# A change to a kernel

A Trainium2 kernel in raw Bass. Each change is traced through the code before it is run; then its result is given, and at the end why.

## The inputs

From the reference program:

~~~python
D_MODEL = 1024
BATCH = 1
SEQ = 128
DEPTH = 1
DEC_BATCH = 1
DEC_SEQ = 512
PAST_LEN = 128
F32 = jnp.float32
GRID_W = 64
EPS = 1e-6
FNET_W = 256
FNET_GROUPS = 4
LRU_W = 256
LRU_BLOCKS = 4
LRU_CONV = 4
LRU_C = 8.0
SC_W = 256
SC_CONV = 3
MLA_HEADS = 8
Q_LORA = 384
KV_LORA = 256
NOPE = 64
ROPE = 32
V_DIM = 64
QK_DIM = NOPE + ROPE
MLA_OUT = MLA_HEADS * V_DIM
N_FREQ = ROPE // 4
ROPE_BASE = 10000.0
ATTN_SCALE = QK_DIM ** -0.5
Q_BLOCK = 128
N_BRANCH = 4
IN_WIDTHS = (FNET_W, LRU_W, LRU_W, SC_W, SC_W, SC_W, Q_LORA, KV_LORA, ROPE)
D_IN = FNET_W + 2 * LRU_W + 3 * SC_W + Q_LORA + KV_LORA + ROPE
N_GROUPS = 4
EXP_PER_GROUP = 8
N_EXPERTS = N_GROUPS * EXP_PER_GROUP
TOP_K = 2
D_EXPERT = 256
kernel_name = 'hybrid_diffusion_prefix_trunk_step'
~~~

The reference program's inputs, by name, type and shape:

~~~text
x_prompt: float32 [1, 128, 1024]
x_sample: float32 [1, 512, 1024]
cache_ckv: float32 [1, 1, 128, 256]
cache_krope: float32 [1, 1, 128, 32]
state_rglru: float32 [1, 1, 2, 256]
c: float32 [1, 1024]
c_ctx: float32 [1024]
norm1_g: float32 [1, 1024]
norm2_g: float32 [1, 1024]
w_ada: float32 [1, 1024, 6144]
b_ada: float32 [1, 6144]
w_in: float32 [1, 1024, 2208]
lru_conv: float32 [1, 4, 256]
lru_wa: float32 [1, 2, 4, 64, 64]
lru_ba: float32 [1, 2, 256]
lru_wx: float32 [1, 2, 4, 64, 64]
lru_bx: float32 [1, 2, 256]
lru_lam: float32 [1, 2, 256]
sc_conv: float32 [1, 3, 256]
g_qa: float32 [1, 384]
w_qb: float32 [1, 384, 8, 96]
g_kva: float32 [1, 256]
w_kvb: float32 [1, 256, 8, 128]
g_qn: float32 [1, 96]
g_kn: float32 [1, 96]
w_pf: float32 [1, 256, 1024]
w_pl: float32 [1, 256, 1024]
w_ps: float32 [1, 256, 1024]
w_pm: float32 [1, 512, 1024]
w_gate: float32 [1, 1024, 4096]
w_out: float32 [1, 1024, 1024]
w_gr: float32 [1, 1024, 4]
b_gr: float32 [1, 4]
w_er: float32 [1, 1024, 32]
b_er: float32 [1, 32]
w1: float32 [1, 32, 1024, 256]
w3: float32 [1, 32, 1024, 256]
w2: float32 [1, 32, 256, 1024]
~~~

## The kernel

This version passes the check below. Parts that the changes do not touch are left out, as marked.

~~~python
from contextlib import ExitStack
import numpy as np
import concourse.bass as bass
from concourse import mybir
P = 128
D = 1024
KD = D // P
NLAT = 512
NCTX = 128
NT = NLAT + NCTX
TT = NT // P
LT = NLAT // P
# ... lines 13 to 15 left out
H = 8
NOPE, ROPE, VD = 64, 32, 64
QK = NOPE + ROPE
# ... lines 19 to 21 left out
QKV = QL + KVL + ROPE
# ... lines 23 to 25 left out
ADA = 6 * D // P
# ... lines 27 to 45 left out
RING = 4096
EW = KD * 2 * FE + 2 * D
# ... lines 48 to 53 left out
def columns(parts):
    at, where = 0, {}
    for name, width in parts:
        where[name] = (at, at + width)
        at += width
    return where, at
# ... lines 60 to 65 left out
TINY, NTINY = columns([("ss1", TT), ("ss2", TT), ("ssq", 2 * TT), ("sskr", KT), ("rs", 16), ("mhalf", 10),
# ... lines 67 to 77 left out
FRONT += [("vk0", 2), ("vk1", 2), ("kt0", 1), ("vk2", 2), ("kt1", 1), ("vk3", 2), ("kt2", 1), ("vk4", 2), ("kt3", 1),
          ("vk5", 2), ("kt4", 1), ("q0", 1), ("kt5", 1), ("q1", 1), ("qt0", 1), ("q2", 1), ("qt1", 1), ("q3", 1),
          ("qt2", 1), ("q4", 1), ("qt3", 1), ("qt4", 1)]
JOB = {n: i for i, (n, _) in enumerate(FRONT)}
def filled_count(name):
    return JOB[name] + 1
def drained_count(n):
    return sum(d for i, (_, d) in enumerate(FRONT[:n + 1]) if i % 4 == n % 4)
# ... lines 86 to 93 stand in the diff
UNITS = [(2 * p + j, t) for p in range(H // 2) for t in range(TT) for j in range(2)]
PER_PAIR = 2 * TT
# ... lines 96 to 101 stand in the diff
        def sb(name, n, dt=F32):
            return ctx.enter_context(nc.sbuf_tensor(name, [P, n], dt))
        def sem(name):
            return ctx.enter_context(nc.semaphore(name))
        def view(t, at, *shape):
            v = t[:, at:at + int(np.prod(shape))]
            if len(shape) == 1:
                return v
            names = "abcd"[:len(shape)]
            return v.rearrange(f"p ({' '.join(names)}) -> p {' '.join(names)}",
                               **{x: s for x, s in zip(names[1:], shape[1:])})
        psum = ctx.enter_context(nc.psum_tensor("psum", [P, 4, 1024], F32))
        r_w = sb("r_w", 2 * RING)
        xg = view(r_w, EW, 2, D)
        r_h = sb("r_h", KD * NT)
        h1T = view(r_h, 0, KD, NT)
        x1 = view(r_h, 0, TT, D)
        r_a = sb("r_a", H * KEYS)
        xtok = view(r_a, 0, TT, D)
        kT = view(r_a, 0, H, KEYS)
        r_bv = sb("r_bv", KD * NT + 5 * QKV)
        r_b, r_v = r_bv[:, 0:KD * NT], r_bv[:, KD * NT:KD * NT + 5 * QKV]
        adarow = view(r_b, 0, 4 * D)
        qT = view(r_b, 0, H, NT)
        merged = view(r_b, 0, KD, NT)
        h2T = view(r_b, 0, KD, NT)
        y_sb = view(r_bv, EW, 2, D)
# ... lines 129 to 136 left out
        probT = [view(r, 0, 2, LT, NT) for r in (r_w, r_c)]
        probT_ctx = [view(r, PT, 2, NCTX) for r in (r_w, r_c)]
        inv_all = view(r_c, PT + 2 * NCTX, NT)
        r_t = sb("r_t", 2 * H * QK)
        r_sq = sqbuf = sb("sqbuf", H * QK)
        uf = view(r_t, 0, 2, NT)
        tokbuf = view(r_t, 0, 2, H, QK)
        hT = view(r_t, 0, 2, 2, P)
        part_hot = view(r_t, 0, 2 * TT, P)
        gate_e = view(r_t, 2 * FE, 2, FE)
        prob = [r_t[:, 0:NT], r_t[:, NT:2 * NT], r_sq[:, 0:NT]]
        x_hT_sb = view(r_t, 4 * FE, 2, C)
        x_gate = view(r_t, 4 * FE + 2 * C, FE)
        sqx = view(r_v, 0, D)
        qkv_tok = view(r_v, 0, TT, QKV)
        v_sb = view(r_v, 0, KT, H * VD)
        h2_early = view(r_v, 0, H2_EARLY, D)
# ... lines 154 to 161 left out
        r_ys = sb("r_ys", 6 * NT + 4 * D)
        wring = [r_w[:, 0:RING], r_w[:, RING:2 * RING], r_a[:, 0:RING], r_ys[:, 0:RING]]
        r_y, r_s = r_ys[:, 0:6 * NT], r_ys[:, 6 * NT:6 * NT + 4 * D]
        yf = view(r_y, 0, 2, NT)
        yl = view(r_y, 2 * NT, 2, NT)
        ys = view(r_y, 4 * NT, 2, NT)
# ... lines 168 to 178 stand in the diff
        lruw = view(r_lru, 0, 8, P)
        h2 = [h2_early[:, t, :] for t in range(H2_EARLY)] + [view(r_ckv, 0, D), view(r_lru, 0, D)]
        wexp = [r_a[:, 0:EW], r_c[:, 0:EW], r_w[:, 0:EW], r_ys[:, 0:EW]]
        x_wexp = r_bv[:, 0:EW]
        x_rows = r_ys[:, EW:EW + D]
        yab = [view(r_w, t * 2 * D, 2, D) for t in range(4)] + [view(r_a, 0, 2, D)]
        col_hot = view(r_ys, EW, 2 * TT, TCOLS, 3)
        xgT = [view(r_ckv, 0, KD, P), view(r_lru, 0, KD, P)]
        x_xgT = view(r_ckv, D, KD, C)
# ... lines 188 to 204 left out
        R = {}
        at = 0
        for n, w in (("lg", TT * LOGITS), ("e4", TT * NG), ("q4", TT * NG), ("og", TT * NG), ("mul", TT * NE),
                     ("ein", TT * NE8), ("q8", TT * NE8), ("o1", TT * NE8), ("o2", TT * NE8), ("m1", TT * NE),
                     ("m2", TT * NE), ("msum", (2 * TT + 1) * NE), ("pre", TT * NE), ("t3", TT * NE), ("gmax", TT),
                     ("gw", TT), ("mm", TT), ("v1", TT), ("v2", TT), ("ed", TT), ("mul2", 2 * TT * NE), ("sl", 2 * TT), ("part", 2 * TT), ("n", NE), ("ovn", NE),
                     ("incl", NE), ("db", NE), ("one", NE), ("cmp", XCH * NE), ("xe", XCH), ("ge", 2 * TT * (TCOLS + 1)), ("hot", 2 * TT * TCOLS)):
            R[n] = (at, at + w)
            at += w
        assert at <= 5 * QKV
        def r(name):
            return r_v[:, R[name][0]:R[name][1]]
# ... lines 217 to 224 left out
        def tiny(name, i=0, n=None):
            lo, hi = TINY[name]
            return tinys[:, lo + i:(lo + i + n) if n else hi]
# ... lines 228 to 240 left out
        rows_d = nc.dram_tensor("rows_scratch", [8, D], F32, kind="Internal").ap()
        h2_d = nc.dram_tensor("h2_scratch", [NT, D], F32, kind="Internal").ap()
        table_d = nc.dram_tensor("table_scratch", [2 * (TCOLS - PAIRS), C, 3], I32, kind="Internal").ap()
        y_d = nc.dram_tensor("y_scratch", [2 * NT, D], F32, kind="Internal").ap()
# ... lines 245 to 251 stand in the diff
        s_asum = sem("modulation_summed")
        s_scond = sem("scond_ready")
        s_aact = sem("early_act")
# ... lines 255 to 269 left out
        s_yl = sem("yl_ready")
# ... lines 271 to 286 left out
        s_pT = sem("probT_ready")
        s_V = sem("pv_filled")
        s_ri = sem("sum_inverted")
# ... lines 290 to 298 stand in the diff
        s_wo = sem("wout_filled")
        s_x1 = sem("x1_ready")
        s_sq2 = sem("x1_squares")
# ... lines 302 to 350 left out
        def take(eng, name):
            eng.wait_ge(filled, filled_count(name))
# ... lines 353 to 363 left out
                return copy(probT[p % 2][:, h % 2, t, :], psum[:, 2, 0:NT])
            return copy(probT_ctx[p % 2][:, h % 2, :], psum[:, 2, 0:NCTX])
        def ring_wait(eng, name):
# ... lines 367 to 372 stand in the diff
                    with eng.If(o * XBLOCK < n_x):
                        with eng.Fori(0, XBLOCK) as i:
                            with eng.If(o * XBLOCK + i < n_x):
# ... lines 376 to 378 left out
        def _(sp):
            def load(name, dst, src):
                sp.dma_start(dst, src).then_inc(loaded[name], 16)
            def ring_free(name):
                slot, i = USE[name]
                if i:
                    before = RING_USES[slot][i - 1]
                    sp.wait_ge(filled, filled_count(LAST_JOB.get(before, before.replace("ada", "ar"))))
            def ring(name, src):
                ring_free(name)
                slot, _ = USE[name]
                sp.dma_start(wring[slot][:, 0:src.shape[1]], src).then_inc(ring_loaded[slot], 16)
            x_dram = a["x"].rearrange("(t p) d -> p t d", p=P)
            sp.sem_inc(x_go, 1)
# ... lines 393 to 403 left out
            sp.wait_ge(filled, filled_count(f"xt{KD - 1}"))
# ... lines 405 to 415 left out
            for i in range(8, ADA_CHUNKS):
                ring(f"ada{i}", a["w_ada"][i])
            ring("qkvA", a["w_qkv"][0])
# ... lines 419 to 429 stand in the diff
            sp.dma_start(out["krope"], kr_tok[:, LT, :]).then_inc(s_out, 16)
# ... lines 431 to 441 stand in the diff
            def load_w2(e):
                sp.dma_start(wexp[e % 4][:, W13:EW], a["w_e"][e, :, W13:EW]).then_inc(w2_loaded[e % 4], 16)
# ... lines 444 to 457 stand in the diff
                load(n, dst, rows_d[2 * i:2 * i + 2, :].partition_broadcast(P))
            for t in range(TT):
                sp.wait_ge(s_h2, t + 1)
# ... lines 461 to 471 left out
            def load_chunk(x):
                sp.wait_ge(x_go, x + 1)
                sp.wait_ge(s_over, 32)
                e = sp.value_load(xinfo[0:1, bass.ds(x, 1)], min_val=0, max_val=NE - 1)
                sp.dma_start(xtab[0:C, :], table_d[bass.ds(x, 1), :, :].rearrange("a p k -> (a p) k")) \
                    .then_inc(x_idx, 16)
                sp.dma_start(x_wexp, a["w_e"][bass.ds(e, 1), :, :].rearrange("a p n -> (a p) n")).then_inc(x_w, 16)
# ... lines 479 to 500 left out
        def _(pe):
            mm, flip = nc.tensor.matmul, nc.tensor.transpose
# ... lines 503 to 507 left out
            def both(o, w, x, **flags):
                mm(o[:, 0:NLAT], w, x[:, 0:NLAT], **flags)
                return mm(o[:, NLAT:NT], w, x[:, NLAT:NT], **flags)
            def modulation(ch):
                w = ring_wait(pe, f"ada{ch}").rearrange("p (k n) -> p k n", k=KD)
                o = begin(f"ar{ch}")
                for kk in range(2):
                    for j in range(4):
                        ins = mm(o[32 * j:32 * (j + 1), 0:512], scond32[:, 2 * j + kk, :], w[:, 2 * j + kk, :],
                                 start=(kk == 0), stop=(kk == 1))
                ins.then_inc(filled, 1)
            def modulation_T(name, chunks):
                o = begin(name)
                wait_drained(pe, *[f"ar{ch}" for ch in chunks])
                for i, ch in enumerate(chunks):
                    for m in range(4):
                        at = ch % 8 * 512 + m * P
                        ins = flip(o[:, (4 * i + m) * P:(4 * i + m + 1) * P], adarow[:, at:at + P], ident)
                ins.then_inc(filled, 1)
            def tokens_T(k):
# ... lines 528 to 530 left out
                ins.then_inc(filled, 1)
# ... lines 532 to 546 left out
            def wide_z(name):
# ... lines 548 to 552 left out
                ins.then_inc(filled, 1)
            def lru_gates(d, j):
                for x in range(2):
# ... lines 556 to 558 left out
                    both(o, lruw[:, (d * 2 + x) * 2 + j, :], xc[:, j, :], start=True, stop=True).then_inc(filled, 1)
# ... lines 560 to 584 left out
            for t in range(TT):
# ... lines 586 to 589 left out
                ins.then_inc(filled, 1)
# ... lines 591 to 594 left out
            for j in range(2):
# ... lines 596 to 603 left out
                ins.then_inc(filled, 1)
            def qkv(t):
# ... lines 606 to 611 left out
                ins.then_inc(filled, 1)
            def latents_T(t):
# ... lines 614 to 617 left out
                ins.then_inc(filled, 1)
# ... lines 619 to 628 left out
            flip(o[0:8 * KD, 0:P], rowsrc.rearrange("p i k -> p (i k)"), ident).then_inc(filled, 1)
            def keys_values(t):
# ... lines 631 to 634 left out
                w = ring_wait(pe, "wkv")[:, 0:2 * D].rearrange("p (k n) -> p k n", k=2)
                for k in range(2):
                    for n in range(2):
                        ins = mm(o[:, n * 512:(n + 1) * 512], ckvT[:, k, t * P:(t + 1) * P],
                                 w[:, k, n * 512:(n + 1) * 512], start=(k == 0), stop=(k == 1))
                ins.then_inc(filled, 1)
            def queries(t):
                o = begin(f"q{t}")
                w = ring_wait(pe, "wq")[:, 0:3 * H * QK].rearrange("p (k n) -> p k n", k=3)
                for k in range(3):
                    x = qcT[:, k, t * P:(t + 1) * P]
                    mm(o[:, 0:512], x, w[:, k, 0:512], start=(k == 0), stop=(k == 2))
                    ins = mm(o[:, 512:H * QK], x, w[:, k, 512:H * QK], start=(k == 0), stop=(k == 2))
                ins.then_inc(filled, 1)
            def heads_T(name, n):
# ... lines 650 to 653 left out
                ins.then_inc(filled, 1)
# ... lines 655 to 663 left out
            heads_T("qt4", KT + TT - 1)
            for s in range(4):
                pe.wait_ge(drained[s], LAST_IN_SLOT[s])
            def scores(i):
# ... lines 668 to 671 left out
                if t < LT:
                    mm(o[:, 0:NLAT], q, kT[0:QK, h, 0:NLAT], start=True, stop=True)
                    ins = mm(o[:, NLAT:NT], q, kT[0:QK, h, NT:KEYS], start=True, stop=True)
                else:
                    ins = mm(o[:, 0:NCTX], q, kT[0:QK, h, NLAT:NT], start=True, stop=True)
# ... lines 677 to 687 left out
            def values(p):
# ... lines 689 to 691 left out
                for j, kt in enumerate((0, 1, 2, 3, 5)):
                    for i in range(2):
                        at = (2 * p + i) * VD
                        mm(psum[i * VD:(i + 1) * VD, 3, 0:NLAT], v_sb[:, kt, at:at + VD],
                           probT[p % 2][:, i, :, j * P:(j + 1) * P], start=(j == 0), stop=(j == LT))
                for i in range(2):
                    at = (2 * p + i) * VD
                    ins = mm(psum[i * VD:(i + 1) * VD, 3, NLAT:NT], v_sb[:, LT, at:at + VD], probT_ctx[p % 2][:, i, :],
                             start=True, stop=True)
                ins.then_inc(s_V, 1)
            def inverse(p, taken):
                pe.wait_ge(s_ri, p + 1)
                pe.wait_ge(s_pT, taken)
                for t in range(TT):
                    for i in range(2):
                        w = rinv[:, p % 2, t, i:i + 1].broadcast_to([P, VD])
                        ins = mm(psum[i * VD:(i + 1) * VD, 2, t * P:(t + 1) * P], w, ident, start=True, stop=True)
# ... lines 709 to 717 left out
                    inverse(i // PER_PAIR - 1, i + 1)
            values(H // 2 - 1)
            inverse(H // 2 - 1, len(UNITS))
            pe.wait_ge(s_oTd, 4)
# ... lines 722 to 742 stand in the diff
                    for n in range(2):
                        ins = mm(psum[:, t % 2, n * 512:(n + 1) * 512], merged[:, k, t * P:(t + 1) * P],
                                 w[:, (k % 4) * D + n * 512:(k % 4) * D + (n + 1) * 512],
# ... lines 746 to 758 left out
            def logits(t):
                pe.wait_ge(s_htd, t + 1)
                for k in range(KD):
# ... lines 762 to 769 stand in the diff
                    ins = output_half(t, half)
                    if half:
                        ins.then_inc(s_wo, 1)
# ... lines 773 to 786 left out
            for back in range(TT, -1, -1):
                ins = mm(psum[:, 1, 0:(TT + 1) * NE], ones[:, :] if back else tri,
# ... lines 789 to 791 left out
            for j in range(2 * TT):
                ins = mm(psum[:, 1, 512:512 + 3 * TCOLS], part_hot[:, j, :], col_hot[:, j].rearrange("p c k -> p (c k)"),
# ... lines 794 to 799 left out
            def hidden(halves):
                for k in range(KD):
                    for lo, w, xT in halves:
                        ins = mm(psum[lo:lo + C, 1, 0:2 * FE], xT[:, k, :], w[:, k * 2 * FE:(k + 1) * 2 * FE],
# ... lines 804 to 809 left out
            def project(halves, y):
                for n in range(2):
                    for f in range(2):
                        for lo, w, hid in halves:
                            at = W13 + f * D + n * 512
                            ins = mm(y[lo:lo + C, n * 512:(n + 1) * 512], hid[:, f, :], w[:, at:at + 512],
# ... lines 816 to 821 left out
            for p in range(PAIRS):
# ... lines 823 to 839 left out
                if p:
                    continue
# ... lines 842 to 857 left out
        def _(act):
            step = stepper(act, act_step)
            A = nc.scalar.activation
            act.wait_ge(loaded["cond"], 16)
            A(scond, cond, ACT.Tanh, scale=0.5).then_inc(s_aact, 1)
            act.wait_ge(s_lam, 1)
            A(tiny("lr"), tiny("lm"), ACT.Exp, scale=-1.0).then_inc(s_aact, 1)
            act.wait_ge(loaded["x0"], 16)
            for t in range(TT):
# ... lines 867 to 870 left out
                A(sqx, xtok[:, t, :], ACT.Square, scale=D ** -0.5, accum_out=tiny("ss1", t, 1)).then_inc(s_sq1, 1)
# ... lines 872 to 874 left out
            def modulate(k):
                o = take(act, f"xt{k}")
                A(h1T[:, k, 0:NLAT], o[:, 0:NLAT], ACT.Identity, bias=ada[:, k, 0:1], scale=mod1[:, k, 0:1])
                A(h1T[:, k, NLAT:NT], o[:, NLAT:NT], ACT.Identity, bias=ada[:, k, 1:2],
                  scale=mod1[:, k, 1:2]).then_inc(drain(f"xt{k}"), 1)
# ... lines 880 to 889 left out
            def copy_z(n):
                o = take(act, n)
                kind, j = n[:-1], int(n[-1])
                if kind == "xl":
                    A(xl_pad[:, j, XLAT:XLAT + NLAT], o[:, 0:NLAT], ACT.Copy)
                    A(xl_pad[:, j, XCTX:XCTX + NCTX], o[:, NLAT:NT], ACT.Copy).then_inc(drain(n), 1)
# ... lines 896 to 900 left out
            def lru_act(n):
# ... lines 902 to 908 left out
                A(lt[:, 1, :], o[:, 0:NT], ACT.Tanh, bias=tiny("hb", 4 + n, 1), scale=0.5) \
                    .then_inc(drain(f"l{d}{j}i"), 1)
                wait_drained(act, f"l{d}{j}r")
                step(A(lt[:, 2, :], lt[:, 0, :], ACT.Exp, bias=tiny("nsp4", n, 1), scale=tiny("nsp4", n, 1)))
                A(lt[:, 0, :], lt[:, 0, :], ACT.Tanh, bias=tiny("sp4", n, 1), scale=tiny("sp4", n, 1))
                A(lt[:, 3, :], lt[:, 2, :], ACT.Square).then_inc(s_lact, 1)
            def lru_root(n):
                act.wait_ge(s_ldve, 3 * n + 1)
                A(lt[:, 3, :], lt[:, 3, :], ACT.Sqrt, scale=0.25).then_inc(s_lact, 1)
# ... lines 918 to 933 left out
            for j in range(2):
                act.wait_ge(s_gpoly, j + 1)
                A(yf[:, j, :], yf[:, j, :], ACT.Tanh, scale=GELU_C).then_inc(s_gtanh, 1)
# ... lines 937 to 948 left out
            for t in range(TT):
# ... lines 950 to 952 left out
                A(sqbuf[:, 0:QL], o[:, 0:QL], ACT.Square, scale=QL ** -0.5, accum_out=ssq[:, t, 0:1])
                A(sqbuf[:, QL:QL + KVL], o[:, QL:QL + KVL], ACT.Square, scale=KVL ** -0.5,
                  accum_out=ssq[:, t, 1:2]).then_inc(s_ssq, 1)
            def keys_act(t):
# ... lines 957 to 959 left out
                A(sqbuf[:, 0:H * NOPE], o[:, 0:H * NOPE], ACT.Square).then_inc(s_kss, 1)
                A(v_sb[:, t, :], o[:, 512:1024], ACT.Copy).then_inc(drain(f"vk{t}"), 1)
            def keys_T(t):
                o = take(act, f"kt{t}")
                A(kT[0:QK, :, t * P:(t + 1) * P], o[0:QK, :].rearrange("p (h n) -> p h n", h=H), ACT.Copy) \
                    .then_inc(drain(f"kt{t}"), 1)
            def queries_act(t):
                o = take(act, f"q{t}")
                act.wait_ge(s_krs, KT + t)
                A(sqbuf[:, :], o[:, 0:H * QK], ACT.Square).then_inc(s_kss, 1)
# ... lines 970 to 978 left out
            def exps(i):
# ... lines 980 to 986 left out
                A(prob[i % 3][:, 0:w], psum[:, i % 2, 0:w], ACT.Exp, bias=tiny("nmx", i % 2, 1),
                  accum_out=rsum[:, p % 2, t, h % 2:h % 2 + 1]).then_inc(s_prob, 1)
            def take_inverse(p):
# ... lines 990 to 992 left out
                A(inv_all, psum[:, 2, 0:NT], ACT.Copy).then_inc(s_bcd, 1)
            for i in range(2):
                exps(i)
            for i in range(len(UNITS)):
                if i % 2:
                    act.wait_ge(s_T, i + 1)
                    take_T(act, i, lambda o, x: A(o, x, ACT.Copy)).then_inc(s_pT, 1)
                if i + 2 < len(UNITS):
                    exps(i + 2)
# ... lines 1002 to 1013 stand in the diff
                    act.wait_ge(s_sq2, t)
                A(view(r_t, 0, D), x1[:, t, :], ACT.Square, scale=D ** -0.5,
                  accum_out=tiny("ss2", t, 1)).then_inc(s_sq2, 1)
            def take_h2T(t):
                act.wait_ge(s_ht, t + 1)
                A(h2T[:, :, t * P:(t + 1) * P], psum[:, 3, :].rearrange("p (k n) -> p k n", k=KD), ACT.Copy) \
# ... lines 1020 to 1028 left out
            A(r("e4"), r("e4"), ACT.Exp).then_inc(s_ract, 1)
            act.wait_ge(s_rexp, 2)
            A(r("ed"), r("ed"), ACT.Exp).then_inc(s_ract, 1)
            act.wait_ge(s_tab, 2)
            def take_pair_T(p):
                act.wait_ge(s_xT, p + 1)
                A(xgT[p % 2], psum[:, 0, :].rearrange("p (k n) -> p k n", k=KD), ACT.Copy).then_inc(s_xTd, 1)
            take_pair_T(0)
            for p in range(PAIRS):
                act.wait_ge(s_A, p + 1)
                A(gate_e[:, p % 2, :], psum[:, 1, 0:FE], ACT.Tanh, scale=0.5).then_inc(s_eth, 1)
# ... lines 1040 to 1044 left out
                A(y_sb[:, p % 2, 0:512], psum[:, 2 + p % 2, 0:512], ACT.Copy, scale=pair_w[:, p]).then_inc(s_ya, 1)
                if p:
                    continue
                act.wait_ge(s_slot, 1)
                n_x = act.value_load(xinfo[0:1, XCH:XCH + 1], min_val=0, max_val=XCH)
                def chunk(x):
                    act.wait_ge(x_T, x + 1)
                    A(x_xgT, psum[:, 0, :].rearrange("p (k n) -> p k n", k=KD)[:, :, 0:C], ACT.Copy) \
                        .then_inc(x_Td, 1)
                    act.wait_ge(x_A, x + 1)
                    A(x_gate[0:C, :], psum[0:C, 1, 0:FE], ACT.Tanh, scale=0.5).then_inc(x_th, 1)
                    act.wait_ge(x_Y, x + 1)
                    A(x_rows[0:C, :], psum[0:C, 3, :], ACT.Copy, scale=x_wt[0:C]).then_inc(x_yd, 1)
                overflow(act, n_x, chunk)
        @block.vector
        def _(dve):
# ... lines 1061 to 1105 left out
            def take_modulation(name, dst, bias):
# ... lines 1107 to 1109 left out
                v.tensor_tensor(dst, adasum.rearrange("p (g m) c -> p g m c", g=2), bias, ALU.add).then_inc(s_asum, 1)
# ... lines 1111 to 1127 left out
            def take_late(i):
                at = 16 + 8 * i
                take_modulation(f"ada_b{i}", ada[:, at:at + 8, :].rearrange("p (g m) c -> p g m c", g=2),
                                spread(col("b_ada", at, 8).rearrange("p (g m) -> p g m", g=2), 3, 2))
            def conv(src, width, taps, w, dst, lat, cx, done):
# ... lines 1133 to 1140 left out
                at = cx - lat
                v.scalar_tensor_tensor(out=dst[:, NLAT:NT], in0=src[:, at + k:at + k + NCTX], scalar=w(k),
                                       in1=convt[:, at:at + NCTX], op0=ALU.mult, op1=ALU.add).then_inc(done, 1)
# ... lines 1144 to 1161 left out
            def lru_dve(n):
# ... lines 1163 to 1171 left out
                if d == 0:
# ... lines 1173 to 1178 left out
                    dve.sem_inc(s_ldve, 1)
                else:
# ... lines 1181 to 1189 left out
                    dve.sem_inc(s_ldve, 1)
                    v.scalar_tensor_tensor(out=yl[:, j, :], in0=yl[:, j, :], scalar=0.5, in1=gl[:, j, :],
                                           op0=ALU.mult, op1=ALU.mult).then_inc(s_yl, 1)
# ... lines 1193 to 1251 left out
            dve.sem_inc(s_rowsT, 1)
            def keys_dve(t):
                o, b = take(dve, f"vk{t}"), t % 2
                if t >= 2:
                    dve.wait_ge(filled, filled_count(f"kt{t - 2}"))
# ... lines 1257 to 1259 left out
                step(v.tensor_reduce(rs[:, b, :], sqbuf[:, 0:512].rearrange("p (h n) -> p h n", h=H), AX.X, ALU.add))
# ... lines 1261 to 1269 left out
            def queries_dve(t):
                n = KT + t
                o, b = take(dve, f"q{t}"), n % 2
                dve.wait_ge(filled, filled_count(f"kt{n - 2}" if n - 2 < KT else f"qt{n - 2 - KT}"))
# ... lines 1274 to 1276 left out
                step(v.tensor_reduce(rs[:, b, :], sqbuf[:, :].rearrange("p (h n) -> p h n", h=H), AX.X, ALU.add))
# ... lines 1278 to 1309 left out
            for i in range(len(UNITS)):
# ... lines 1311 to 1316 left out
                if p and i % PER_PAIR == 0:
                    invert(p - 1)
                if p and i % PER_PAIR == 1:
# ... lines 1320 to 1344 stand in the diff
                k = 0 if t < LT else 1
                dve.wait_ge(s_wo, t + 1)
                if t:
# ... lines 1348 to 1356 left out
            wide2 = view(r_y, 2 * D, D)
# ... lines 1358 to 1371 left out
            def first_of_max(x, n, m, eq, hot, rev):
                step(v.tensor_tensor(eq, x, spread(m, 2, n), ALU.is_equal))
                step(v.tensor_tensor(eq, eq, spread(const(rev), 1, TT), ALU.mult))
                step(v.tensor_reduce(r("mm"), eq, AX.X, ALU.max))
                step(v.tensor_tensor(hot, eq, spread(r("mm"), 2, n), ALU.is_equal))
            step(v.tensor_reduce(r("gmax"), lg[:, :, 0:NG], AX.X, ALU.max))
            v.tensor_tensor(r3("e4", NG), lg[:, :, 0:NG], spread(r("gmax"), 2, NG), ALU.subtract).then_inc(s_rexp, 1)
            first_of_max(lg[:, :, 0:NG], NG, r("gmax"), r3("q4", NG), r3("og", NG), "rev4")
# ... lines 1380 to 1382 left out
            for g in range(NG):
                v.tensor_tensor(r3("mul", NE)[:, :, g * NE8:(g + 1) * NE8], lg[:, :, NG + g * NE8:NG + (g + 1) * NE8],
                                spread(r3("og", NG)[:, :, g], 2, NE8), ALU.mult).then_inc(s_part, 1)
# ... lines 1386 to 1397 left out
            v.tensor_tensor(r("ed"), r("v2"), r("v1"), ALU.subtract).then_inc(s_rexp, 1)
            for g in range(NG):
                gg = spread(r3("og", NG)[:, :, g], 2, NE8)
# ... lines 1401 to 1419 left out
            step(v.tensor_tensor(r("db"), r("incl"), r("ovn"), ALU.subtract))
            step(v.tensor_scalar(r("db"), r("db"), float(C), float(MAIN - C), ALU.mult, ALU.add))
            step(v.tensor_tensor(r("db"), r("db"), const("ebase"), ALU.subtract))
# ... lines 1423 to 1426 left out
            both = r_v[:, R["m1"][0]:R["m2"][1]].rearrange("p (i n) -> p i n", i=2)
            step(v.tensor_tensor(r("mul2").rearrange("p (i n) -> p i n", i=2), spread(r("t3"), 1, 2), both, ALU.mult))
# ... lines 1429 to 1432 left out
            step(v.tensor_reduce(r("part"), ge, AX.X, ALU.add))
            step(v.scalar_tensor_tensor(out=r("part"), in0=r("part"), scalar=-float(P), in1=r("sl"), op0=ALU.mult,
                                        op1=ALU.add))
            step(v.tensor_scalar(r("part"), r("part"), float(P), None, ALU.add))
# ... lines 1437 to 1449 left out
            for p in range(PAIRS):
# ... lines 1451 to 1464 left out
                if p:
                    continue
# ... lines 1467 to 1480 left out
            for t in range(TT):
# ... lines 1482 to 1485 left out
                if t in BY_POOL:
                    ins.then_inc(s_ysum, 1)
                    continue
# ... lines 1489 to 1491 left out
        def _(pool):
            g = nc.gpsimd
            step = stepper(pool, pool_step)
            def rstd(x, n, done, add_eps=True):
                if add_eps:
                    step(g.tensor_scalar(x, x, EPS, None, ALU.add))
                g.tensor_tensor(x, x, tiny("mhalf", 0, n), ALU.pow).then_inc(done, 1)
# ... lines 1499 to 1510 left out
            def rotate(src, dst, cos, sin, shape, m):
# ... lines 1512 to 1517 left out
                g.tensor_tensor(dst[0], tmp[0], tmp[1], ALU.subtract)
                return g.tensor_tensor(dst[1], tmp[2], tmp[3], ALU.add)
# ... lines 1520 to 1534 left out
            for t in range(TT):
# ... lines 1536 to 1540 left out
                ins = g.tensor_tensor(tail, tail, spread(row("gq"), 1, H), ALU.mult)
                if t < LT:
                    step(ins)
                    halves = (tail[:, :, 0:HALF], tail[:, :, HALF:ROPE])
# ... lines 1545 to 1550 stand in the diff
            def gather(dst, idx, done):
                pool.indirect_dma_start(dst, None, h2_d, bass.IndirectOffsetOnAxis(ap=idx, axis=0),
                                        bounds_check=NT - 1, oob_is_err=False).then_inc(done, 16)
            def scatter(src, idx, done):
                pool.indirect_dma_start(y_d, bass.IndirectOffsetOnAxis(ap=idx, axis=0), src, None,
                                        bounds_check=2 * NT - 1, oob_is_err=False).then_inc(done, 16)
# ... lines 1557 to 1565 left out
            for p in range(PAIRS):
# ... lines 1567 to 1571 left out
                if p != 1:
                    continue
                pool.wait_ge(s_slot, 1)
                n_x = pool.value_load(xinfo[0:1, XCH:XCH + 1], min_val=0, max_val=XCH)
                pool.sem_inc(x_pause, 1)
# ... lines 1577 to 1591 left out
            for i, t in enumerate(BY_POOL):
# ... lines 1593 to 1622 left out
def kernel(x_prompt, x_sample, cache_ckv, cache_krope, state_rglru, c, c_ctx,
           norm1_g, norm2_g, w_ada, b_ada, w_in, lru_conv, lru_wa, lru_ba, lru_wx, lru_bx,
           lru_lam, sc_conv, g_qa, w_qb, g_kva, w_kvb, g_qn, g_kn, w_pf, w_pl, w_ps, w_pm,
           w_gate, w_out, w_gr, b_gr, w_er, b_er, w1, w3, w2):
# ... lines 1627 to 1637 left out
    for x, w in enumerate((f(lru_wa)[0], f(lru_wx)[0])):
# ... lines 1639 to 1650 left out
    gate = f(w_gate)[0].reshape(KD, P, 4, KD, P)
# ... lines 1652 to 1670 left out
        "w_br": _tiles(wbr, P),
# ... lines 1672 to 1676 left out
    ins, given = {}, {}
# ... lines 1678 to 1680 left out
        ins[name] = nc.dram_tensor(f"in_{name}", list(v.shape), F32, kind="ExternalInput").ap()
# ... lines 1682 to 1688 left out
~~~

## The check

Each version is built for the chip and then run in the instruction-level simulator with its race detector on. The run must end, and the outputs must be finite and agree with the reference within bounds. A version can fail by a data race, a semaphore race, a deadlock, NaN or inf, wrong values, a read of memory that it has not written, or a refusal by the build. The simulator fills memory that was never written with NaN and refuses most reads of bytes that still belong to an earlier tile. The race detector takes semaphore waits and drains, with what follows from them, as order. Queue order serves between TensorE's matmuls and transposes, except in the row-tile case below; on another engine it does not order a compute instruction's write after an earlier compute instruction's read, whatever the distance. It also counts as data races, when nothing orders them, two engines on one PSUM bank and 32-partition quadrant, reads included; two matmuls from different row tiles of one tiling mode into one bank and quadrant; and two Pool instructions in which different Q7 cores both read or both write the same 16 partitions, the cores being counted from each operand's start partition. A wait on an engine's compute instruction covers its earlier compute instructions. Most reads of SBUF or PSUM bytes last written under another tensor's name are refused, padding included.

## Change 1, to the kernel above

~~~diff
--- before.py
+++ after.py
@@ -86,8 +86,8 @@
 LAST_IN_SLOT = [drained_count(max(i for i in range(len(FRONT)) if i % 4 == s)) for s in range(4)]
 RING_USES = [["ada0", "ada3", "win1", "dft", "wq"], ["ada2", "win0", "win2", "qkvA", "wkv"],
              [f"ada{i}" for i in range(4, ADA_CHUNKS)] + ["qkvB"], ["ada1"]]
-for half, gates in enumerate(RING_USES[:2]):
-    gates += [f"gate{i}" for i in range(half, KD, 2)] + ["woutA" if half == 0 else "woutB"]
+RING_USES[0].append("woutA")
+RING_USES[1].append("woutB")
 USE = {n: (slot, i) for slot, names in enumerate(RING_USES) for i, n in enumerate(names)}
 LAST_JOB = {"win0": "c1", "win1": "gl1", "win2": "uf1", "dft": "fy1", "qkvA": "qkv4", "qkvB": "qkv4", "wkv": "vk5",
             "wq": "q4"}
@@ -96,6 +96,8 @@
 H2_EARLY = 3
 BY_POOL = (0, 1, 2)
 BRANCH = [(0, 2), (2, 4), (4, 6), (6, 10)]
+HK, HT = KD // 2, NT // 2
+GATE_UNITS = KD // 2 * 4
 def build(nc, a, out):
     ctx = ExitStack()
     with ctx:
@@ -168,11 +170,14 @@
         lt = view(r_s, 0, 4, NT)
         xc = view(r_s, 4 * NT, 2, NT)
         convt = sqbuf[:, 0:XW]
-        wb = view(r_s, 0, 2, 10, P)
-        gth = view(r_s, 20 * P, 2, NT)
+        h1_mix = view(r_s, 0, 3, HK, HT)
+        w_mix = [view(r_w, at, HK, P) for at in (3 * D, 3 * D + 512, RING + 3 * D, RING + 3 * D + 512)]
         rot = view(r_s, 20 * P, 4, P)
-        acc = view(r_v, 0, NT)
-        gtmp = sqbuf[:, 0:NT]
+        acc = view(r_v, 0, 2, NT)
+        gth = view(r_v, 2 * NT, 2, NT)
+        p1_sb, u2_sb = r_v[:, 4 * NT:4 * NT + HT], r_v[:, 4 * NT + HT:5 * NT]
+        u3_sb, u4_sb = sqbuf[:, 0:HT], sqbuf[:, HT:NT]
+        gtmp = view(r_t, 0, 4, HT)
         g1_row, a2_row, b2_row, g2_row = (view(r_y, 0, 2, D), view(r_s, 0, 2, D), view(r_s, 2 * D, 2, D),
                                           view(r_d, 0, 2, D))
         r_lru = sb("lruw", 8 * P)
@@ -245,7 +250,7 @@
         loaded = {n: sem("loaded_" + n) for n in ("cond", "cols", "x0", "x1", "consts", "rows", "lruw", "ckv", "krc", "wr",
                                                   "xres", "g1r", "a2r", "b2r", "g2r")}
         ring_loaded = [sem(f"ring_loaded{i}") for i in range(4)]
-        wb_loaded = [sem(f"wb_loaded{i}") for i in range(2)]
+        unit_loaded = [sem(f"gate_unit_loaded{i}") for i in range(2)]
         filled = sem("front_filled")
         drained = [sem(f"drained{i}") for i in range(4)]
         s_set = sem("memsets_done")
@@ -290,9 +295,13 @@
         s_bc = sem("inverse_spread")
         s_bcd = sem("inverse_taken")
         s_oTd = sem("oT_ready")
-        s_G = sem("gate_filled")
+        s_h1m = sem("h1_mixed")
+        s_wm = sem("weights_mixed")
+        s_P = sem("gate_product")
+        s_keep = sem("product_kept")
+        s_gadd = sem("gate_summed")
+        s_gth = sem("gate_ready")
         s_R = sem("branch_filled")
-        s_gth = sem("gate_ready")
         s_mrg = sem("branch_taken")
         s_add = sem("branch_added")
         s_mdone = sem("merged_ready")
@@ -367,6 +376,9 @@
             slot, i = USE[name]
             eng.wait_ge(ring_loaded[slot], 16 * (i + 1))
             return wring[slot]
+        def gate_bank(u, n):
+            at = (7 * u + n) % 4
+            return psum[:, at // 2, at % 2 * 512:at % 2 * 512 + HT]
         def overflow(eng, n_x, body):
             with eng.If(n_x > 0):
                 with eng.Fori(0, (XCH + XBLOCK - 1) // XBLOCK) as o:
@@ -419,11 +431,15 @@
             ring("qkvB", a["w_qkv"][1])
             ring("wkv", a["w_kv"])
             ring("wq", a["w_q"])
-            def gate_weights(m, s):
-                sp.dma_start(wring[s], a["w_gate"][bass.ds(m + s, 1), :, :]
-                             .rearrange("a p n -> (a p) n")).then_inc(ring_loaded[s], 16)
-                sp.dma_start(wb[:, s], a["w_br"][bass.ds(m + s, 1), :, :]
-                             .rearrange("a p (k n) -> (a p) k n", k=10)).then_inc(wb_loaded[s], 16)
+            def gate_unit(u):
+                i, b = divmod(u, 4)
+                lo, hi = BRANCH[b]
+                slot = r_w[:, u % 2 * RING:u % 2 * RING + 3 * D]
+                for j in range(2):
+                    sp.dma_start(slot[:, j * D:(j + 1) * D], a["w_gate"][2 * i + j, :, b * D:(b + 1) * D]) \
+                        .then_inc(unit_loaded[u % 2], 16)
+                    sp.dma_start(slot[:, 2 * D + j * (hi - lo) * P:2 * D + (j + 1) * (hi - lo) * P],
+                                 a["w_br"][2 * i + j, :, lo * P:hi * P]).then_inc(unit_loaded[u % 2], 16)
             sp.wait_ge(s_fin, 4)
             sp.dma_start(out["rglru"], tiny("fin")).then_inc(s_out, 16)
             wait_drained(sp, "ct4")
@@ -431,11 +447,9 @@
             sp.dma_start(out["ckv"].rearrange("p (k t) -> p k t", k=2), ckvT[:, :, NLAT:NT]).then_inc(s_out, 16)
             sp.wait_ge(s_rowsT, 1)
             sp.dma_start(rows_d.rearrange("i (k p) -> (i k) p", p=P), rowsT[0:8 * KD, :]).then_inc(s_rowsd, 16)
-            sp.wait_ge(s_yl, 2)
             sp.wait_ge(s_V, 3)
-            for s in range(2):
-                ring_free(f"gate{s}")
-                gate_weights(0, s)
+            for u in range(2):
+                gate_unit(u)
             sp.wait_ge(s_oTd, 4)
             def load_w13(e):
                 sp.dma_start(wexp[e % 4][:, 0:W13], a["w_e"][e, :, 0:W13]).then_inc(w13_loaded[e % 4], 16)
@@ -444,14 +458,14 @@
             for e in range(2):
                 load_w13(e)
                 load_w2(e)
-            with sp.Fori(2, KD - 1, 2) as m:
-                for s in range(2):
-                    sp.wait_ge(s_R, (m + (s - 1)) * 4)
-                    gate_weights(m, s)
-            for i in range(2):
-                sp.wait_ge(s_R, 4 * (KD - 1 + i))
+            for u in range(2, GATE_UNITS):
+                sp.wait_ge(s_P, 7 * (u - 1))
+                gate_unit(u)
+            sp.wait_ge(s_wm, 4 * GATE_UNITS)
+            for i, done in enumerate((7 * (GATE_UNITS - 1) + 5, 7 * GATE_UNITS)):
+                sp.wait_ge(s_P, done)
                 sp.dma_start(wring[i], a["w_out"][i]).then_inc(ring_loaded[i], 16)
-            sp.wait_ge(s_mdone, KD)
+            sp.wait_ge(s_mdone, GATE_UNITS)
             sp.wait_ge(s_rowsd, 16)
             load("xres", x1, x_dram)
             for i, (n, dst) in enumerate((("g1r", g1_row), ("a2r", a2_row), ("b2r", b2_row), ("g2r", g2_row))):
@@ -722,21 +736,50 @@
             pe.wait_ge(s_yl, 2)
             pe.wait_ge(s_ys, 2)
             inputs = [yf[:, 0], yf[:, 1], yl[:, 0], yl[:, 1], ys[:, 0], ys[:, 1]] + [oT[:, i] for i in range(4)]
-            with pe.Fori(0, KD - 1, 2) as m:
-                for s in range(2):
-                    pe.wait_ge(ring_loaded[s], m * 8 + 16 * (USE[f"gate{s}"][1] + 1))
-                    pe.wait_ge(wb_loaded[s], m * 8 + 16)
-                    w = wring[s].rearrange("p (b k n) -> p b k n", b=4, k=KD)
-                    for b, (lo, hi) in enumerate(BRANCH):
-                        og, ob = psum[:, (2 * b) % 4, :], psum[:, (2 * b + 1) % 4, :]
-                        pe.wait_ge(s_gth, m * 4 + (4 * s + b + 1))
-                        for k in range(KD):
-                            ins = both(og, w[:, b, k, :], h1T[:, k, :], start=(k == 0), stop=(k == KD - 1))
-                        ins.then_inc(s_G, 1)
-                        pe.wait_ge(s_mrg, m * 4 + (4 * s + b + 1))
+            lo_t, hi_t = slice(0, HT), slice(HT, NT)
+            def gate_product(u, n, w, x):
+                for k in range(HK):
+                    ins = mm(gate_bank(u, n), w[:, k, :], x[:, k, :], start=(k == 0), stop=(k == HK - 1))
+                ins.then_inc(s_P, 1)
+            pe.wait_ge(s_h1m, 4)
+            low, high = h1T[:, 0:HK, :], h1T[:, HK:KD, :]
+            for u in range(GATE_UNITS):
+                lo, hi = BRANCH[u % 4]
+                at = u % 2 * RING
+                pe.wait_ge(unit_loaded[u % 2], 64 * (u // 2 + 1))
+                w = view(r_w, at, 2, 2, HK, P)
+                wb = view(r_w, at + 2 * D, 2, hi - lo, P)
+                def branch(j):
+                    if u:
+                        pe.wait_ge(s_mrg, 4 * u)
+                    for n, part in enumerate((lo_t, hi_t)):
                         for kk in range(lo, hi):
-                            ins = both(ob, wb[:, s, kk, :], inputs[kk], start=(kk == lo), stop=(kk == hi - 1))
-                        ins.then_inc(s_R, 1)
+                            ins = mm(psum[:, 2 + j, n * 512:n * 512 + HT], wb[:, j, kk - lo, :], inputs[kk][:, part],
+                                     start=(kk == lo), stop=(kk == hi - 1))
+                    ins.then_inc(s_R, 1)
+                if u:
+                    pe.wait_ge(s_gadd, 7 * (u - 1) + 3)
+                gate_product(u, 0, w[:, 0, 0], low[:, :, lo_t])
+                if u:
+                    pe.wait_ge(s_gadd, 7 * (u - 1) + 5)
+                gate_product(u, 1, w[:, 0, 1], high[:, :, lo_t])
+                if u:
+                    pe.wait_ge(s_gadd, 7 * (u - 1) + 6)
+                pe.wait_ge(s_wm, 4 * u + 2)
+                gate_product(u, 2, w_mix[1], h1_mix[:, 1])
+                if u:
+                    pe.wait_ge(s_gadd, 7 * u)
+                pe.wait_ge(s_wm, 4 * u + 3)
+                gate_product(u, 3, w_mix[2], low[:, :, hi_t])
+                branch(0)
+                pe.wait_ge(s_keep, u + 1)
+                gate_product(u, 4, w_mix[0], h1_mix[:, 0])
+                pe.wait_ge(s_gadd, 7 * u + 1)
+                gate_product(u, 5, w[:, 1, 1], h1_mix[:, 2])
+                branch(1)
+                pe.wait_ge(s_gadd, 7 * u + 2)
+                pe.wait_ge(s_wm, 4 * u + 4)
+                gate_product(u, 6, w_mix[3], high[:, :, hi_t])
             def output_half(t, half):
                 w = ring_wait(pe, "woutA" if half == 0 else "woutB")
                 for k in range(4 * half, 4 * half + 4):
@@ -762,8 +805,7 @@
                     ins = mm(psum[:, 2, t * LOGITS:(t + 1) * LOGITS], h2T[:, k, t * P:(t + 1) * P], w_r[:, k, :],
                              start=(k == 0), stop=(k == KD - 1))
                 return ins
-            pe.wait_ge(s_mdone, KD)
-            pe.wait_ge(s_gth, 4 * KD + 2)
+            pe.wait_ge(s_mdone, GATE_UNITS)
             pe.wait_ge(loaded["wr"], 16)
             for half in range(2):
                 for t in range(2):
@@ -1002,12 +1044,20 @@
                 if i > PER_PAIR and i % PER_PAIR == 1:
                     take_inverse(i // PER_PAIR - 1)
             take_inverse(H // 2 - 1)
-            act.sem_inc(s_gth, 2)
-            with act.Fori(0, KD - 1, 2) as m:
-                for g in range(8):
-                    act.wait_ge(s_G, m * 4 + (g + 1))
-                    act.wait_ge(s_mrg, m * 4 + (g + 1))
-                    A(gth[:, g % 2, :], psum[:, (2 * g) % 4, 0:NT], ACT.Tanh, scale=0.5).then_inc(s_gth, 1)
+            def gate(j, half):
+                part = gth[:, j, half * HT:(half + 1) * HT]
+                A(part, part, ACT.Tanh, scale=0.5).then_inc(s_gth, 1)
+            for u in range(GATE_UNITS):
+                act.wait_ge(s_P, 7 * u + 1)
+                A(p1_sb, gate_bank(u, 0), ACT.Copy).then_inc(s_keep, 1)
+                act.wait_ge(s_gadd, 7 * u + 1)
+                gate(0, 0)
+                act.wait_ge(s_gadd, 7 * u + 5)
+                gate(1, 1)
+                act.wait_ge(s_gadd, 7 * u + 6)
+                gate(1, 0)
+                act.wait_ge(s_gadd, 7 * u + 7)
+                gate(0, 1)
             def squares(t):
                 act.wait_ge(s_x1, t + 1)
                 if t:
@@ -1320,25 +1370,51 @@
                     take_output(p - 1)
             invert(H // 2 - 1)
             take_output(H // 2 - 1)
-            dve.sem_inc(s_mrg, 2)
-            with dve.Fori(0, KD - 1, 2) as m:
-                for g in range(8):
-                    s, b = divmod(g, 4)
-                    dve.wait_ge(s_gth, m * 4 + (g + 3))
-                    dve.wait_ge(s_R, m * 4 + (g + 1))
-                    v.scalar_tensor_tensor(out=acc if b == 0 else gtmp, in0=gth[:, g % 2, :], scalar=1.0,
-                                           in1=psum[:, (2 * g + 1) % 4, 0:NT], op0=ALU.add, op1=ALU.mult) \
-                        .then_inc(s_mrg, 1)
-                    if b == 0:
-                        continue
-                    dve.wait_ge(s_mrg, m * 4 + (g + 3))
+            QUADS = ((0, 0), (1, 1), (1, 0), (0, 1))
+            for u in range(GATE_UNITS):
+                i, b = divmod(u, 4)
+                def merge(n):
+                    j, half = QUADS[n]
+                    part = slice(half * HT, (half + 1) * HT)
+                    dve.wait_ge(s_R, 2 * u + 1 + j)
+                    dve.wait_ge(s_gth, 4 * u + 1 + n)
+                    v.scalar_tensor_tensor(out=acc[:, j, part] if b == 0 else gtmp[:, n, :], in0=gth[:, j, part],
+                                           scalar=1.0, in1=psum[:, 2 + j, half * 512:half * 512 + HT], op0=ALU.add,
+                                           op1=ALU.mult).then_inc(s_mrg, 1)
+                def gather_branch(n):
+                    j, half = QUADS[n]
+                    part = slice(half * HT, (half + 1) * HT)
+                    dve.wait_ge(s_mrg, 4 * u + n + 1)
+                    if b > 1:
+                        dve.wait_ge(s_add, 8 * i + 4 * (b - 2) + n + 1)
                     if b < 3:
-                        v.tensor_tensor(acc, acc, gtmp, ALU.add).then_inc(s_add, 1)
-                        dve.wait_ge(s_add, m * 2 + (2 * s + b))
+                        v.tensor_tensor(acc[:, j, part], acc[:, j, part], gtmp[:, n, :], ALU.add).then_inc(s_add, 1)
                     else:
-                        v.tensor_tensor(merged[:, bass.ds(m + s, 1), :].rearrange("p a n -> p (a n)"), acc, gtmp,
-                                        ALU.add).then_inc(s_mdone, 1)
-                        dve.wait_ge(s_mdone, m + (s + 1))
+                        v.tensor_tensor(merged[:, 2 * i + j, part], acc[:, j, part], gtmp[:, n, :], ALU.add) \
+                            .then_inc(s_mdone, 1)
+                def gate_sum(product, more, dst):
+                    dve.wait_ge(s_P, 7 * u + product + 1)
+                    v.tensor_tensor(dst, gate_bank(u, product), more, ALU.add).then_inc(s_gadd, 1)
+                dve.wait_ge(s_keep, u + 1)
+                gate_sum(1, p1_sb, gth[:, 0, 0:HT])
+                gate_sum(2, p1_sb, u2_sb)
+                dve.wait_ge(s_gadd, 7 * u + 2)
+                gate_sum(3, u2_sb, u3_sb)
+                merge(0)
+                gate_sum(4, u2_sb, u4_sb)
+                dve.wait_ge(s_gadd, 7 * u + 3)
+                gate_sum(4, u3_sb, gth[:, 1, HT:NT])
+                gate_sum(5, u3_sb, gth[:, 1, 0:HT])
+                merge(1)
+                merge(2)
+                dve.wait_ge(s_gadd, 7 * u + 4)
+                gate_sum(6, u4_sb, gth[:, 0, HT:NT])
+                merge(3)
+                if b:
+                    for n in range(4):
+                        gather_branch(n)
+                if b == 3:
+                    dve.wait_ge(s_mdone, 4 * (i + 1))
             dve.wait_ge(loaded["xres"], 16)
             dve.wait_ge(loaded["g1r"], 16)
             def residual(t):
@@ -1545,6 +1621,29 @@
                     ins = rotate(halves, halves, spread(cos[:, t, :], 1, H), spread(sin[:, t, :], 1, H), None,
                                  lambda x: x.rearrange("p (h n) -> p h n", h=H))
                 ins.then_inc(s_tok, 1)
+            pool.wait_ge(filled, filled_count("qt4"))
+            low, high = h1T[:, 0:HK, :], h1T[:, HK:KD, :]
+            lo_t, hi_t = slice(0, HT), slice(HT, NT)
+            g.tensor_tensor(h1_mix[:, 0], low[:, :, hi_t], low[:, :, lo_t], ALU.subtract).then_inc(s_h1m, 1)
+            pool.wait_ge(s_h1m, 1)
+            g.tensor_tensor(h1_mix[:, 1], high[:, :, hi_t], h1_mix[:, 0], ALU.subtract).then_inc(s_h1m, 1)
+            pool.wait_ge(s_h1m, 2)
+            g.tensor_tensor(h1_mix[:, 2], high[:, :, lo_t], h1_mix[:, 1], ALU.subtract).then_inc(s_h1m, 1)
+            g.tensor_tensor(low[:, :, hi_t], high[:, :, hi_t], low[:, :, hi_t], ALU.subtract).then_inc(s_h1m, 1)
+            for u in range(GATE_UNITS):
+                pool.wait_ge(unit_loaded[u % 2], 64 * (u // 2 + 1))
+                w = view(r_w, u % 2 * RING, 2, 2, HK, P)
+                for n, (free, x, y, op) in enumerate(((5, w[:, 1, 0], w[:, 1, 1], ALU.add),
+                                                      (3, w_mix[0], w[:, 0, 0], ALU.subtract),
+                                                      (4, w[:, 0, 0], w[:, 1, 0], ALU.subtract),
+                                                      (7, w[:, 0, 1], w_mix[1], ALU.subtract))):
+                    if u:
+                        pool.wait_ge(s_P, 7 * (u - 1) + free)
+                    if n == 1:
+                        pool.wait_ge(s_wm, 4 * u + 1)
+                    if n == 3:
+                        pool.wait_ge(s_wm, 4 * u + 2)
+                    g.tensor_tensor(w_mix[n], x, y, op).then_inc(s_wm, 1)
             for t in range(TT):
                 pool.wait_ge(s_sq2, t + 1)
                 rstd(tiny("ss2", t, 1), 1, s_r2)
~~~

### Trace

Step 1. The hunks in order.
- RING_USES: gates removed, "woutA"/"woutB" appended. New constants HK=4, HT=320, GATE_UNITS=16.
- Views: h1_mix in r_s, w_mix in r_w, acc/gth/p1_sb/u2_sb in r_v, u3_sb/u4_sb in sqbuf, gtmp in r_t.
- Semaphores: unit_loaded replaces wb_loaded; s_G goes; s_h1m, s_wm, s_P, s_keep, s_gadd arrive.
- gate_bank maps products to four PSUM banks.
- SP: gate_unit issues four DMAs per unit; wout loads and s_mdone counts change; the s_yl wait and ring_free go.
- PE: seven products and two branches per unit. The s_gth wait before output goes.
- ACT: keep p1, four tanh quarters. DVE: seven sums, four merges, four gathers.
- Pool: mixes of h1T and weights.

Step 2. Algebra. Let A be weights (row j, k half) and B be h1T (k half, token half). w_mix is S1=A21+A22, S2=S1-A11, S3=A11-A21, S4=A12-S2. h1_mix is T1=B12-B11, T2=B22-T1, B21-T2, and B12 becomes T3=B22-B12. Products are A11B11, A12B21, S2T2, S3T3, S1T1, A22(B21-T2), S4B22. Sums: p0+p1=C11; u2=p0+p2; u3=u2+p3; u4=u2+p4; u3+p4=C22; u3+p5=C21; u4+p6=C12. This is Winograd's form, with signs right. C22 goes to `gth[:, 1, HT:NT]`, C21 to `gth[:, 1, 0:HT]`, C12 to `gth[:, 0, HT:NT]`.

Step 3. Extents. h1_mix is 3*4*320=3840, within 4096. w_mix sits at 3072, 3584, 7168, 7680, each 512 wide, ending at 8192. A unit is 2048 plus at most 2*4*128=1024, so 3072 and clear of w_mix. The r_v views end at 3200 of 3360. gtmp is 1280 of 1536; sqbuf use is 640 of 768.

Step 4. Does Pool spoil h1T for someone? It waits `filled_count("qt4")`, the last front job, so PE's front reads are past. The in-place write follows `pool.wait_ge(s_h1m, 2)`, which covers the first mix's read of low hi_t. PE waits `s_h1m, 4`. r_s previously held lt, xc and rot; the last rotate carries s_tok. The wait inside heads_T is left out, so how qt4 depends on s_tok cannot be read here. The removed `s_yl` wait protected r_s from wb; wb now lands in r_w. No printed reader of r_s remains in attention.

Step 5. Unit loading. Units 0 and 1 follow `s_V, 3`: values(2) has read probT[0] in r_w, and p=3 uses r_c. Older ring readers wkv and wq are earlier PE work. Unit 2 waits s_P 7, all products of unit 0; the last needed s_wm 4, hence Pool's reads too. Unit 15 waits s_P 98, the end of unit 13. Four DMAs give 64, and `64 * (u // 2 + 1)` asks for every increment; none of the next use can mix in. That matters because the Trainium skill's DMA page warns that two in-flight transfers sharing a semaphore make partial counts meaningless.

Step 6. Weight mixes. Pool frees are 5 for w_mix[0] (product 4), 3 for w_mix[1] (product 2), 4 for w_mix[2], 7 for w_mix[3]. Does Pool's own read race its rewrite? `n == 3` of unit u reads w_mix[1]; the rewrite in u+1 follows the wait s_wm 4(u+1)+1, a later Pool instruction, so covered. w_mix[0] read by n=1 has completed before product 2, hence before s_P 7u+5. Reads after writes wait 4u+1 and 4u+2. All operands start at partition 0, so cores do not cross. The skill's GPSIMD page says consecutive Pool instructions are no barrier; nothing above leans on that.

Step 7. PSUM. Product q reuses q-4's bank. In unit u: p0 displaces old p3 (sum 3, waited +3), p1 old p4 (sums 4 and 5, waited +5), p2 old p5 (+6), p3 old p6 (7u), p4 displaces p0 (s_keep), p5 p1 (7u+1), p6 p2 (7u+2). For unit 1, q=7 is bank 3, last used by q=3. Every displacement matches. Branches use banks 4-7 after s_mrg 4u. For unit 0, scores in slots 0 and 1 were read before `inverse` waited s_pT; slots 2 and 3 rest on `s_oTd, 4`, whose take_output is left out.

Step 8. DVE hazards. RAW: u2 waited at 7u+2, u3 at 7u+3, u4 at 7u+4. WAR across units: gth[0,0] was read by merge(0), issued before sums 4 and 5; PE's product 1 waited +5 and DVE waits that product. u2 is rewritten after product 2, which waited +6. u3, u4, the other gth quarters and gtmp are rewritten after DVE waits 7(u+1)+2, covering everything earlier. p1_sb is rewritten by ACT after it waited all seven sums. acc restarts after `dve.wait_ge(s_mdone, 4 * (i + 1))`. s_add: b=2 waits 8i+n+1, b=3 waits 8i+4+n+1; each i adds 8.

Step 9. Tanh order (0,0),(1,1),(1,0),(0,1) equals QUADS, so 4u+1+n is right. First writes over v_sb come after s_P 1, and PE's values(3) precedes it. sqbuf and r_t held prob, already transposed by PE.

Step 10. Can it hang? In unit 1, p0 needs s_gadd 3, p1 needs 5, p2 needs 6, p3 needs 7; sum 7 needs s_P 7 and s_wm 4 only. merge(0) needs branch(0), which needs s_mrg 4u of the previous unit. merge(3) of the previous unit needs s_gth 4u, from sum 7. Product 4 needs only s_keep. No cycle at unit 0, 1 or 15.

Step 11. The tail. woutA's index is 5, so ring_wait asks 96: five ring loads plus one. Same for woutB. Its load waits s_wm 64 and s_P 110, past product 4 of unit 15; the second waits 112. mdone totals 4*4=16. Removing the s_gth wait: s_mdone 16 covers DVE, which waited the last s_gth and s_keep. xres overwrites h1T after the same count, with PE finished.

Step 12. Legality: each DVE operation takes at most one PSUM input, Pool touches only SBUF, each matmul stays in one bank at 320 columns. Net four more semaphores; the total is not printed.

Step 13. Nothing found fails. The riskiest access is the in-place T3 write into h1T, closed by `pool.wait_ge(filled, filled_count("qt4"))` and `pe.wait_ge(s_h1m, 4)`. What remains is unseen users of r_s or h1T and fp32 rounding from the extra sums, which should be small. The forecast is a pass.

Verdict before the run: it passes the check (chance of passing: 83 in 100).

### Result

The version passed the check. It also gave the right result on a Trainium2 chip.

## Why change 1 passed

A near version failed with a data race:

~~~text
RaceCondition: Single-core race (core 0)
WRITE(r_w) without proper synchronization with prior op READ(r_w) which is Pool instruction #135, but this WRITE is only synchronized with Pool instructions through #134. The current op is SDMA packets on HWDGE queue of SP (qSPDynamicHW) engines 0,1,2,3,4,5,6,7,8,9,10,11,12,13,14,15 (#102 on engine 0).
Prior Instruction I-6235 :  PL TensorTensor wait:S[weights_mixed]>=62 out=[dt.float32@r_w_set+7680:[[8192, 128], [1, 512]]] in=[dt.float32@r_w_set+4608:[[8192, 128], [1, 512]], dt.float32@r_w_set+3584:[[8192, 128], [1, 512]]] op=AluOpType.subtract  update:S[weights_mixed]++1
[cut]
~~~

From that version to this one:

~~~diff
--- before.py
+++ after.py
@@ -462,4 +462,5 @@
                 sp.wait_ge(s_P, 7 * (u - 1))
                 gate_unit(u)
+            sp.wait_ge(s_wm, 4 * GATE_UNITS)
             for i, done in enumerate((7 * (GATE_UNITS - 1) + 5, 7 * GATE_UNITS)):
                 sp.wait_ge(s_P, done)
~~~

The weak place is the handover of `r_w` to the output weights. `wring[0]` is columns 0 to 4095 of `r_w`. `w_mix[0]` and `w_mix[1]`, at 3072 and 3584, lie inside it. The woutA load waits `s_P` for 7*15+5 = 110, product 4 of unit 15. That covers PE's reads in this half, since products 5 and 6 and `branch(1)` of unit 15 read the other one.

It does not cover Pool. The newest `s_wm` value PE has waited for by then is 4*15+3 = 63. Pool's 64th mix, `n == 3`, still reads `w_mix[1]`. Only product 6 waits for 64, and it is counted as 112. `sp.wait_ge(s_wm, 4 * GATE_UNITS)` closes this by waiting for 64.

The near version lacked that line. Its message shows the Pool instruction with wait `weights_mixed>=62`, reading +4608 and +3584 and writing +7680: unit 15's fourth mix. The SP DMA was ordered through Pool #134 but not #135. That the DMA is the woutA load follows from the code; the message gives only its queue.

The rule comes from the message and the check: a DMA's write over bytes that another engine read earlier needs a wait, or a drain with what follows from it, that covers that read. Inside the loop, `sp.wait_ge(s_P, 7 * (u - 1))` includes product 6 and so covers the fourth mix.

The trace in hindsight. The forecast was right. Step 11 named the deciding wait, "s_wm 64 and s_P 110", but not why 110 alone fails: PE has then waited only for mix 63. Step 13 put the main risk elsewhere, on the T3 write.

Step 10 is false twice. "sum 7 needs s_P 7 and s_wm 4 only": on DVE it also follows `merge(1)` and `merge(2)`, needing `s_R` 2 and `s_gth` 3, and a wait for `s_gadd` 4. "Product 4 needs only s_keep": it also queues behind product 3 and `branch(0)` with their waits. There is still no cycle.

Steps 4, 7 and 12 rested on left-out lines, and step 13 guessed at rounding; the pass settles these for the check, and the chip's right result supports the values.

To carry over. When a buffer with derived operands inside it is handed to a new load partway through the last round, check that the load waits for every engine that reads there, including the engine that makes the derived operands, and not only for the consumer's count.
